# A change to a kernel

A Trainium2 kernel in raw Bass. Each change is traced through the code before it is run; then its result is given, and at the end why.

## The inputs

From the reference program:

~~~python
D_MODEL = 1024
BATCH = 1
SEQ = 256
DEPTH = 2
F32 = jnp.float32
EPS = 1e-6
MEM_LEN = 256
MAX_POS_OFFSET = 1024
SSM_WIDTH = 512
SSM_GROUP = 16
SSM_GROUPS = SSM_WIDTH // SSM_GROUP
SSM_STATE = 64
DT_MIN = 1e-3
DT_MAX = 1e-1
ATT_HEAD_DIM = 64
ATT_SLOTS = 4
DIL_PAIRS = ((128, 1), (512, 4), (2048, 16))
N_DIL = len(DIL_PAIRS)
ATT_HEADS = ATT_SLOTS * N_DIL
ATT_WIDTH = ATT_HEADS * ATT_HEAD_DIM
ATT_OUT = ATT_SLOTS * ATT_HEAD_DIM
BLOCK = 128
ROPE_THETA = 10000.0
X_HEADS = 4
X_HEAD_DIM = 128
X_WIDTH = X_HEADS * X_HEAD_DIM
N_BRANCH = 3
IN_COLS = SSM_WIDTH + 3 * ATT_WIDTH + X_WIDTH + N_BRANCH * D_MODEL
D_FF = 2816
N_EXPERTS = 8
TOP_K = 2
D_FF_EXPERT = 3584
N_DENSE = (DEPTH + 1) // 2
N_MOE = DEPTH // 2
kernel_name = 'hybrid_s5_dilated_memory_moe_block'
~~~

The reference program's inputs, by name, type and shape:

~~~text
x: float32 [1, 256, 1024]
mem: float32 [1, 256, 1024]
positions: int32 [1, 256]
norm_mix: float32 [2, 1024]
w_in: float32 [2, 1024, 6400]
ssm_a_re: float32 [2, 32, 64]
ssm_a_im: float32 [2, 32, 64]
ssm_log_dt: float32 [2, 32]
ssm_b_re: float32 [2, 32, 64, 16]
ssm_b_im: float32 [2, 32, 64, 16]
ssm_c_re: float32 [2, 32, 16, 64]
ssm_c_im: float32 [2, 32, 16, 64]
ssm_d: float32 [2, 512]
ssm_w_glu: float32 [2, 512, 1024]
w_ssm_out: float32 [2, 512, 1024]
att_q_norm: float32 [2, 64]
att_k_norm: float32 [2, 64]
w_att_out: float32 [2, 256, 1024]
norm_mem: float32 [2, 1024]
w_mem_kv: float32 [2, 1024, 1024]
mem_q_norm: float32 [2, 128]
mem_k_norm: float32 [2, 128]
w_mem_out: float32 [2, 512, 1024]
w_o: float32 [2, 1024, 1024]
norm_ffn: float32 [2, 1024]
ffn_w_gate: float32 [1, 1024, 2816]
ffn_w_up: float32 [1, 1024, 2816]
ffn_w_down: float32 [1, 2816, 1024]
moe_w_router: float32 [1, 1024, 8]
moe_w_gate: float32 [1, 8, 1024, 3584]
moe_w_up: float32 [1, 8, 1024, 3584]
moe_w_down: float32 [1, 8, 3584, 1024]
~~~

## The kernel

This version passes the check below. Parts that the changes do not touch are left out, as marked.

~~~python
import math
from contextlib import ExitStack
import numpy as np
import concourse.bass as bass
from concourse import mybir
F32 = mybir.dt.float32
F32R = mybir.dt.float32r
I32 = mybir.dt.int32
ALU = mybir.AluOpType
ACT = mybir.ActivationFunctionType
AX = mybir.AxisListType
P = 128
BANK = 512
# ... lines 14 to 21 left out
def decoder_trunk(nc, x_in, mem_in, positions, norm_mix, w_in, a_re, a_im, log_dt, b_re, b_im,
# ... lines 23 to 25 left out
    _, SEQ, D = x_in.shape
    MEM = mem_in.shape[1]
    L = norm_mix.shape[0]
    C = SEQ // P
    KD = D // P
# ... lines 31 to 41 left out
    SPAN = 128
# ... lines 43 to 50 left out
    NE = router.shape[2]
# ... lines 52 to 54 left out
    KT = TILE // BANK
# ... lines 56 to 58 left out
    KV_TILES, IN_FULL = 4, COLS // BANK
    MIX_TILES = KV_TILES + 2 * IN_FULL + 1 + 2 + 2 + 1 + 2 + 4
    NF = FF // 256
    FFN_TILES = 3 * NF
# ... lines 63 to 68 left out
    def sem(name):
        if name not in sems:
            sems[name] = ctx.enter_context(nc.semaphore(name))
        return sems[name]
    def buffers(stack):
        return lambda name, shape, dt=F32: stack.enter_context(nc.sbuf_tensor(name, shape, dt))
    with ctx:
        sb = buffers(ctx)
        ps = ctx.enter_context(nc.psum_tensor("ps", [P, 8, BANK], F32))
# ... lines 78 to 83 left out
        h_hi = renamed("h_hi", [P, C, D], F32R)
# ... lines 85 to 90 left out
        with ExitStack() as idle_ring:
            aT_last = buffers(idle_ring)("aT_last", [P, 2, BANK], F32R)
            h_lo = buffers(idle_ring)("h_lo", [P, C, D], F32R)
            xe = buffers(idle_ring)("xe", [P, KD, 2 * P])
# ... lines 95 to 97 left out
        ones = sb("ones", [P, P])
        before = sb("before", [P, P])
        ramp_i = sb("ramp_i", [P, SEQ], I32)
        ramp = sb("ramp", [P, SEQ])
# ... lines 102 to 104 left out
        gains = par[:, 0:3 * L * KD].rearrange("p (i l k) -> p i l k", i=3, l=L)
        dsk = par[:, 3 * L * KD:3 * L * KD + L * KS].rearrange("p (l q) -> p l q", l=L)
        gmq = par[:, NPAR - 2 * L:NPAR].rearrange("p (g l) -> p l g", g=2)
        ss = sb("ss", [P, 4])
        rs = sb("rs", [P, 4])
# ... lines 110 to 182 left out
        ffn = ExitStack()
        fb = buffers(ffn)
        hi = fb("hi", [P, H, TILE], F32R)
        lo = fb("lo", [P, H, TILE], F32R)
        aT_hi = fb("aT_hi", [P, BANK], F32R)
        aT_lo = fb("aT_lo", [P, BANK], F32R)
        gate_act = fb("gate_act", [P, BANK])
        act_out = fb("act_out", [P, BANK])
        dense_only = ExitStack()
# ... lines 192 to 198 stand in the diff
        y_lo = fb("y_lo", [P, D], F32R)
        disp_plain = renamed("disp_plain", [P, C, 2, P], F32)
        disp = fb("disp", [P, C, 2, P], F32R)
        dispT = fb("dispT", [P, C * P], F32R)
# ... lines 203 to 209 stand in the diff
        most = fb("most", [P, 1], I32)
        ffn.close()
        TURNS = MOE_TILES // RM
        def expert_tile(p):
            return ring_e[:, p % RM, :] if p % RM < RM - 1 else hT[:].rearrange("p k t -> p (k t)")
# ... lines 215 to 217 left out
        def spread(a, axis, n):
            a = a.unsqueeze(axis)
            shape = list(a.shape)
            shape[axis] = n
            return a.to_broadcast(shape)
# ... lines 223 to 278 left out
        COL_TILES = 2 + IN_FULL + 1 + 2 + 1 + 3 * 2 + 2
# ... lines 280 to 303 left out
            return sem(name), count + l * {"columns_done": COL_TILES}.get(name, MIDDLE)
# ... lines 305 to 323 left out
        def batches_to(l, name):
            n = KD // 2 + l * sum(b for _, b in BATCHES)
            for key, b in BATCHES:
                n += 0 if l > 0 and key in ("ssm", "b", "b2", "c") else b
                if key == name:
                    return n
# ... lines 330 to 360 left out
                        sp.wait_ge(sem(name), count + (0 if n < BASE[1] + R else {"columns_done": COL_TILES}.get(name, MIDDLE)))
# ... lines 362 to 439 left out
            sp.wait_ge(sem("routed"), 1)
# ... lines 441 to 449 left out
        def _(pool):
            built = sem("pool_chain")
            n = [0]
            def chain(ins):
                n[0] += 1
                ins.then_inc(built, 1)
                pool.wait_ge(built, n[0])
# ... lines 457 to 524 left out
            for c in range(C):
                chain(nc.gpsimd.memset(gmask(c, 0), 0.0))
                chain(nc.gpsimd.affine_select(out=gmask(c, 0), in_=gmask(c, 0), compare_op=ALU.is_ge, fill=NEG,
                                              base=SPAN - c * P, pattern=[[1, (c + 1) * P]], channel_multiplier=-1))
            pool.wait_ge(sem("grid_ready"), 1)
            for c in range(C):
                for g in range(NG):
                    last = nc.gpsimd.affine_select(out=gmask(c, g), in_=gmask(c, g), compare_op=ALU.is_ge, fill=NEG,
                                                   base=c * P, pattern=[[-1, (c + 1) * P]], channel_multiplier=1)
# ... lines 534 to 544 left out
            rsqrt_mean(rs[:, 0:C], ss[:, 0:C], D, (sem("mem_squared"), 1), sem("mem_rs"))
            for l in range(L):
                if l == 0:
                    second_input(0)
                rsqrt_mean(rs[:, 2:2 + C], ss[:, 2:2 + C], D, (sem("x_squared"), 2 * l + 1), sem("x_rs"))
# ... lines 550 to 552 left out
                for v in range(NV):
                    if l == 0 and v == 1:
                        pool.wait_ge(sem("rope_ready"), 1)
                        pool.wait_ge(params, 16 * 2 * L)
# ... lines 557 to 560 left out
                    if v == 3 and l == 0:
                        pool.wait_ge(sem("qk_squared"), 1)
                        chain(nc.gpsimd.tensor_scalar(flat(rqk), flat(rqk), 1.0 / HD, EPS, ALU.mult, ALU.add))
                        for heads, done in ((slice(0, HEADS), "q_rs"), (slice(HEADS, 2 * HEADS), "qk_rs")):
                            nc.gpsimd.tensor_tensor(rqk2[:, :, heads], rqk[:, :, heads],
                                                    half_neg[:, 0:C * HEADS].rearrange("p (c h) -> p c h", c=C),
                                                    ALU.pow).then_inc(sem(done), 1)
# ... lines 568 to 570 left out
                        continue
                    w = wv[v % 2]
                    pool.wait_ge(sem("states_turned"), NV * l + v + 1)
                    nc.gpsimd.tensor_tensor(w[:, :, 0, :], wc[:, :, 0, :], wp[:, :, 1, :], ALU.subtract)
                    nc.gpsimd.tensor_tensor(w[:, :, 1, :], wc[:, :, 1, :], wp[:, :, 0, :], ALU.add).then_inc(
# ... lines 576 to 581 stand in the diff
                    ssm_zeros(1)
                    second_input(1)
                    second_output(1)
                    rotary_gains(1)
        @block.tensor
        def _(pe):
# ... lines 588 to 615 left out
            def part(n, i, tiles, lhs, k_tile, width=BANK, between=None):
                pair = 2 * (acc[0] % 2)
                if acc[0] >= 2 and i == 0:
                    pe.wait_ge(sem("columns_used"), acc[0] - 1)
                w_hi, w_lo = split_weights(n + i, width, 1)
                for c in range(C):
# ... lines 622 to 628 left out
                                             first, end)
                    if c == 0 and between is not None:
                        between()
                if i < tiles - 1:
                    last.then_inc(sem("middle_tiles_used"), 1)
# ... lines 634 to 640 stand in the diff
                w_hi, w_lo = split_weights(n + 2 * i + half)
                for c in range(C):
                    for k in range(KT):
# ... lines 644 to 649 stand in the diff
            def block_pairs(src, k0, k1, wait):
                for k in range(k0, k1, 2):
                    batch([src[:, c, (k + i) * P:(k + i + 1) * P] for i in range(2) for c in range(C)], wait)
            def mixer(l):
# ... lines 654 to 672 left out
                block_pairs(x, 0, KD, (sem("x_loaded"), 16) if l == 0 else (sem("x_ready"), 1))
# ... lines 674 to 678 left out
                pe.wait_ge(sem("transposed_used"), batches_to(l, "h"))
# ... lines 680 to 693 left out
                    pe.wait_ge(sem("columns_used"), acc[0])
# ... lines 695 to 712 left out
                def rotated_input(v):
# ... lines 714 to 719 left out
                    for r in range(2):
                        col = SEQ + r * HALF
                        for late in range(2):
                            for s, j in enumerate(visit_groups(v)):
                                o = 32 * s
                                u = step_of(uT[o:o + 32, j // 4, :], "p (k m) -> p m k")
                                if late:
                                    last = nc.tensor.matmul(ps[:, 4 + s, col + 1:col + HALF], bT2[o:o + 32, j // 4, r, :],
                                                            u[:, 1, 0:HALF - 1], start=False, stop=True,
                                                            skip_group_check=True)
# ... lines 730 to 733 left out
                def direct_output(v):
                    if v < NV - 1:
                        pe.wait_ge(sem("bu_used"), NV * l + v + 2)
                    nc.tensor.matmul(step_of(ps[:, 6 + v % 2, 0:SEQ], "p (k m) -> p m k")[:, 1, :], mT[:, v, :],
                                     step_of(uT[:, v, :], "p (k m) -> p m k")[:, 1, :], start=True, stop=False,
                                     skip_group_check=True)
# ... lines 740 to 779 left out
                    head_blocks(z, MQ0, XH, (sem("columns_used"), all_columns))
# ... lines 781 to 827 left out
                        pe.wait_ge(sem("columns_used"), acc[0] - 1)
# ... lines 829 to 838 left out
                        last.then_inc(sem("columns_done"), 1)
# ... lines 840 to 862 left out
                            pe.wait_ge(sem("columns_used"), acc[0] - 1)
# ... lines 864 to 870 left out
                            last.then_inc(sem("columns_done"), 1)
                            narrow = narrow_rows(0)
                        elif t == "out":
                            pe.wait_ge(sem("columns_used"), COL_TILES * l + SOUT_COL)
# ... lines 875 to 885 left out
                pe.wait_ge(sem("transposed_used"), batches_to(l, "att_out"))
                w_hi, w_lo = split_weights(n + 2, D)
                for half in range(2):
                    pair = 2 * (acc[0] % 2)
                    pe.wait_ge(sem("columns_used"), acc[0] - 1)
# ... lines 891 to 897 left out
                    last.then_inc(sem("columns_done"), 1)
                pe.wait_ge(sem("transposed_used"), batches_to(l, "mem_out"))
                part(n + 3, 0, 1, omT, KS)
                part(n + 4, 0, 1, omT, KS, between=lambda: block_pairs(merged, 0, KT, (sem("merged_ready"), 2 * l + 1)))
                n += 5
                pe.wait_ge(sem("transposed_used"), batches_to(l, "mem_out") + 2)
                out_half_part(n, 0, 0)
                block_pairs(merged, KT, KD, (sem("merged_ready"), 2 * l + 2))
# ... lines 906 to 912 stand in the diff
                return (hi[:, m % H, :].rearrange("p (k n) -> p k n", n=width),
                        lo[:, m % H, :].rearrange("p (k n) -> p k n", n=width))
            def dense():
                def hidden(m, half, shift=0, between=None, bank=0):
# ... lines 917 to 952 left out
                hidden(0, 0, between=lambda: block_pairs(x, KT, KD, (sem("x_mixed"), 1)))
# ... lines 954 to 983 left out
                step(NF - 1, 3 * (NF - 2), NF)
                down(NF, FFN_TILES - 1, 0, False, True, lhs=(end_hi, end_lo))
            def experts():
                def keep_busy(count):
# ... lines 988 to 1017 stand in the diff
                            for c in range(C):
                                last = nc.tensor.matmul(o, part_[:, c, k * P:(k + 1) * P],
                                                        disp[:, c].rearrange("p i s -> p (i s)"),
                                                        start=i == 0 and c == 0, stop=i == 1 and c == C - 1,
                                                        skip_group_check=True)
                    last.then_inc(sem("gathered"), 1)
                def hidden(bank, m, shift, expert_=None):
                    for i in range(2):
                        if expert_ is not None:
                            pe.wait_ge(sem("xe_ready"), 2 * expert_ + 1 + i)
# ... lines 1028 to 1061 left out
                def expert(pair, odd, last_one):
# ... lines 1063 to 1072 left out
                    def step(f, shift, first, between=None, gathers=None):
# ... lines 1074 to 1076 left out
                        if gathers == 1:
                            pe.wait_ge(sem("xe_scaled"), 2 * pair + 3)
# ... lines 1079 to 1092 left out
                    for c, half in ADD_BY_HALVES if last_one else ADD_BY_ROWS:
                        if (c, half) == (0, 0) and last_one:
                            pe.wait_ge(sem("y_half_ready"), e // NE + 1)
                        elif c == 0 and half == (1 if last_one else 0):
                            pe.wait_ge(sem("y_ready"), e + 1)
                        t = slice(c * P, (c + 1) * P)
                        o = ps[:, ADD_BANKS[2 * c + half], :]
                        d = slice(half * BANK, (half + 1) * BANK)
                        nc.tensor.matmul(o, dispT[:, t], y_hi[:, d], start=True, stop=False)
                        nc.tensor.matmul(o, dispT[:, t], y_lo[:, d], start=False, stop=True).then_inc(
# ... lines 1103 to 1121 stand in the diff
                    else:
                        gather(pair0, 0)
                        gather(pair0, 1, 4)
                    gate_first(2 * pair0)
                    if pair0 == 0:
                        for p in range(NE // 2 - 1):
                            expert(p, 0, False)
                            expert(p, 1, False)
                    else:
                        with pe.Fori(0, NE // 2 - 1) as p:
                            expert(p + pair0, 0, False)
                            expert(p + pair0, 1, False)
                    expert(NE // 2 - 1 + pair0, 0, False)
                    expert(NE // 2 - 1 + pair0, 1, True)
                one_pass(0)
                pe.wait_ge(sem("routed"), 1)
# ... lines 1138 to 1146 left out
        def _(act):
            emptied = [0]
            cols = [0]
# ... lines 1150 to 1175 left out
                act.wait_ge(sem("columns_done"), cols[0] + 1)
# ... lines 1177 to 1188 left out
                last.then_inc(sem("columns_used"), 1)
            def sum_squares(slot, src, done, junk=h):
                for c in range(C):
                    last = nc.scalar.activation(junk[:, c, 0:D], src[:, c, :], ACT.Square,
                                                accum_out=ss[:, slot + c:slot + c + 1])
                last.then_inc(sem(done), 1)
# ... lines 1195 to 1216 left out
            def mixer(l):
                if l > 0:
                    act.wait_ge(sem("x_ready"), l)
                if l == 0:
# ... lines 1221 to 1223 left out
                    for q in range(0, KD, 2):
# ... lines 1225 to 1228 left out
                        for i in range(2):
                            last = nc.scalar.activation(xT_hi[:, q + i, :], b[:, i * SEQ:(i + 1) * SEQ], ACT.Copy,
                                                        scale=gains[:, 1, 0, q + i:q + i + 1])
# ... lines 1232 to 1244 left out
                def input_transposed():
                    for q in range(0, KD, 2):
                        act.wait_ge(sem("transposed"), emptied[0] + 1)
                        b = ps[:, 4 + emptied[0] % 4, :]
                        for i in range(2):
                            last = nc.scalar.activation(in_hi[:, q + i, :], b[:, i * SEQ:(i + 1) * SEQ], ACT.Copy,
                                                        scale=gains[:, 0, l, q + i:q + i + 1])
# ... lines 1252 to 1255 left out
                    act.wait_ge(sem("columns_done"), cols[0] + 1)
# ... lines 1257 to 1260 left out
                    last.then_inc(sem("columns_used"), 1)
# ... lines 1262 to 1347 left out
                        act.wait_ge(sem("columns_used"), cols[0])
# ... lines 1349 to 1401 left out
                for s in range(UNITS + 2):
# ... lines 1403 to 1413 left out
                    elif s < UNITS:
                        c, hd = (s - ATT_UNITS) // 2, (s - ATT_UNITS) % 2 * 2
                        act.wait_ge(sem("max_ready"), UNITS * l + s + 1)
                        for i in range(2):
                            last = nc.scalar.activation(
                                pr[:, s % 2, i * MEM:(i + 1) * MEM], ps[:, 4, i * MEM:(i + 1) * MEM], ACT.Exp,
                                scale=scale_mq[:, c, hd + i:hd + i + 1], bias=rm[:, 0, c, hd + i:hd + i + 1],
                                accum_out=rm[:, 1, c, hd + i:hd + i + 1])
# ... lines 1422 to 1428 left out
                                act.wait_ge(sem("columns_done"), cols[0] + 1)
                                act.wait_ge(sem("columns_used"), cols[0])
                                pair = 2 * (cols[0] % 2)
                                nc.scalar.activation(sig, ps[:, pair:pair + 2, :], ACT.Sigmoid).then_inc(
                                    sem("columns_used"), 1)
                            cols[0] += 1
                        elif t == "transposes":
                            act.wait_ge(sem("columns_done"), cols[0] + 1)
# ... lines 1437 to 1441 left out
                            act.wait_ge(sem("columns_used"), cols[0])
# ... lines 1443 to 1451 left out
                act.wait_ge(sem("columns_used"), COL_TILES * l + FIRST_OUT)
# ... lines 1453 to 1483 left out
            def dense():
                def split(m, shift, after=True, pair=None):
                    n = MIX_TILES + m
                    up = None if pair is None else (up_full[n % R], 16 * pair)
                    hi_part(ring[:, n % R, :], (full[n % R], 16 * (n // R + 1 + shift)), m, 3 * shift, after, up)
                for half in range(2):
                    act.wait_ge(sem("columns_done"), COL_TILES - 1 + half)
                    split(half, 0, False, 1)
                    for q in range(half * KT, (half + 1) * KT, 2):
                        act.wait_ge(sem("transposed"), emptied[0] + 1)
                        b = ps[:, 4 + emptied[0] % 4, :]
                        for i in range(2):
                            last = nc.scalar.activation(hT_hi[:, q + i, :], b[:, i * SEQ:(i + 1) * SEQ], ACT.Copy,
                                                        scale=gains[:, 2, 0, q + i:q + i + 1])
                        last.then_inc(sem("hT_hi_ready"), 1)
                        emptied[0] += 1
                act.wait_ge(sem("x_mixed"), 1)
                load_rates(nc.scalar, 1)
                sum_squares(2, x, "x_squared")
                def silu(gate_done, bank=0):
                    act.wait_ge(sem("split_used"), gate_done)
                    for c in range(C):
                        o = slice(c * 256, (c + 1) * 256)
                        last = nc.scalar.activation(gate_act[:, o], ps[:, bank + c, 0:256], ACT.Silu,
                                                    scale=rs[:, 2 + c:3 + c])
# ... lines 1509 to 1556 left out
                split(FFN_TILES - 1, 0)
                act_hi(NF, end_hi)
                for i in range(2):
                    act.wait_ge(sem("split_used"), FFN_TILES - 2 + i)
                    weights_high(1)
            def experts():
# ... lines 1563 to 1586 stand in the diff
                    nc.scalar.activation(xe_hi[:, k], xe[:, k, odd * P:(odd + 1) * P], ACT.Copy).then_inc(
                        sem("xe_hi_ready"), 1)
                def expert(pair, odd, last_one):
                    e = 2 * pair + odd
                    a0 = NF + NFE * e
                    s0 = MOE_TILES * e
                    M = FFN_TILES
# ... lines 1594 to 1597 left out
                    def act_hi(a, down_done, dst=aT_hi):
                        act.wait_ge(sem("actT_done"), a)
                        act.wait_ge(sem("split_used"), down_done)
                        nc.scalar.activation(dst[:, 0:BANK], ps[:, 2, :], ACT.Copy).then_inc(sem("aT_hi_ready"), 1)
# ... lines 1602 to 1623 left out
                    if last_one:
                        rest = slice(BANK, D)
                        act.wait_ge(sem("y_half_done"), e // NE + 1)
                        nc.scalar.activation(y_hi[:, 0:BANK], ps[:, 4, :], ACT.Copy).then_inc(sem("y_half_hi_ready"), 1)
                    act.wait_ge(sem("split_used"), M + s0 + MOE_TILES)
                    nc.scalar.activation(y_hi[:, rest], flat_banks(4, 2)[:, rest], ACT.Copy).then_inc(
                        sem("y_hi_ready"), 1)
                    if not last_one:
                        split(2, e + 1)
                def one_pass(pair0):
                    base = 2 * pair0
# ... lines 1635 to 1642 stand in the diff
                    expert(NE // 2 - 1 + pair0, 0, False)
                    expert(NE // 2 - 1 + pair0, 1, True)
                one_pass(0)
                act.wait_ge(sem("routed"), 1)
                busiest = act.value_load(most[0:1, 0:1])
                with act.If(busiest > P):
                    one_pass(NE // 2)
# ... lines 1650 to 1654 left out
        def _(dve):
            done = sem("vector_chain")
            n = [0]
            V = nc.vector
            def chain(ins):
                n[0] += 1
                ins.then_inc(done, 1)
                dve.wait_ge(done, n[0])
# ... lines 1663 to 1892 left out
                    dve.wait_ge(sem("columns_used"), COL_TILES * l + 2 + (3, 4)[i])
# ... lines 1894 to 1927 left out
            def attention(l):
# ... lines 1929 to 1941 left out
                for s in range(UNITS + 2):
# ... lines 1943 to 1977 left out
                        dve.wait_ge(sem("columns_used"), COL_TILES * l + VALUE_COL - 1)
                        dve.wait_ge(sem("columns_done"), COL_TILES * l + VALUE_COL)
                        pair = 2 * ((VALUE_COL - 1) % 2)
                        V.tensor_tensor(sout, ps[:, pair:pair + 2, :], sig, ALU.mult).then_inc(sem("columns_used"), 1)
                        dve.wait_ge(sem("columns_used"), COL_TILES * l + VALUE_COL)
                        V.memset(stat[:, 0, 3:4], 0.0).then_inc(sem("glu_done"), 1)
                    if s >= 1 and FILL[s - 1][0] == "transposes":
                        dve.wait_ge(sem("soT_hi_ready"), l + 1)
                        pair = 2 * ((SOUT_COL - 1) % 2)
                        V.tensor_tensor(flat(soT_lo), ps[:, pair:pair + 2, :].rearrange("p b n -> p (b n)"),
                                        flat(soT_hi).bitcast(F32), ALU.subtract).then_inc(sem("columns_used"), 1)
            cols = [0]
            def gate_of(b, half):
                return z[:, :, GATE0 + b * D + half * BANK:GATE0 + b * D + (half + 1) * BANK]
            def gated(b, half):
                dve.wait_ge(sem("columns_done"), cols[0] + 1)
# ... lines 1994 to 1996 left out
                V.tensor_tensor(dst, ps[:, pair:pair + 2, :], g, ALU.mult).then_inc(sem("columns_used"), 1)
                cols[0] += 1
            def add_branch(b, half):
                o = slice(half * BANK, (half + 1) * BANK)
                dve.wait_ge(sem("columns_used"), cols[0])
# ... lines 2002 to 2006 left out
            def residual(l, half):
                dve.wait_ge(sem("columns_done"), cols[0] + 1)
                pair = 2 * (cols[0] % 2)
                o = slice(half * BANK, (half + 1) * BANK)
                cols[0] += 1
                V.tensor_tensor(x[:, :, o], ps[:, pair:pair + 2, :], x[:, :, o], ALU.add).then_inc(
# ... lines 2013 to 2018 stand in the diff
                operand_low(oT, 0, 2, batches_to(l, "mem_qk"))
                dve.wait_ge(sem("ssm_gate_ready"), l + 1)
                gated(0, 0)
                operand_low(omT, 0, XH, batches_to(l, "att_out"))
# ... lines 2023 to 2042 left out
            def lo_part(src, m, shift):
                dve.wait_ge(sem("hi_ready"), m + 1 + shift)
                last = V.tensor_tensor(lo[:, m % H, :], src, hi[:, m % H, :].bitcast(F32), ALU.subtract)
                last.then_inc(sem("lo_ready"), 1)
# ... lines 2047 to 2054 left out
            def dense():
                def split(m, shift):
                    n_ = MIX_TILES + m
                    lo_part(ring[:, n_ % R, :], m, 3 * shift)
# ... lines 2059 to 2114 left out
                split(FFN_TILES - 1, 0)
                act_low(NF, end_hi, end_lo)
                weights_low(1, 2)
                dve.wait_ge(sem("split_used"), FFN_TILES)
                for c in range(C):
                    last = V.tensor_tensor(x[:, c, :], ps[:, 4 + 2 * c:6 + 2 * c, :].rearrange("p b n -> p (b n)"),
                                           x[:, c, :], ALU.add)
# ... lines 2122 to 2135 stand in the diff
                other = spread(lg[:], 2, NE)
                for c in range(C):
                    V.tensor_tensor(cmp_[:, 1, c], other[:, c], mine[:, c], ALU.is_equal)
                for c in range(C):
                    last = V.tensor_tensor(cmp_[:, 0, c], other[:, c], mine[:, c], ALU.is_gt)
# ... lines 2141 to 2172 stand in the diff
            def experts():
                route()
# ... lines 2175 to 2188 stand in the diff
                    V.tensor_tensor(xe_lo[:, k], xe[:, k, odd * P:(odd + 1) * P], xe_hi[:, k].bitcast(F32),
                                    ALU.subtract).then_inc(sem("xe_ready"), 1)
                def split(p, e):
                    lo_part(expert_tile(p), FFN_TILES + p, MOE_TILES * e)
                def add_rows(e_here, e, order=ADD_BY_ROWS):
                    dve.wait_ge(sem("added"), 4 * e + 1)
                    for i, (c, half) in enumerate(order):
                        o = slice(half * BANK, (half + 1) * BANK)
                        dve.wait_ge(sem("combined"), 4 * e + i + 1)
                        V.scalar_tensor_tensor(x[:, c, o], ps[:, ADD_BANKS[2 * c + half], :],
                                               gate[:, c, bass.ds(e_here, 1)], x[:, c, o], ALU.mult,
                                               ALU.add).then_inc(sem("added"), 1)
                def expert(e_here, pair, odd, first_one, last_one):
# ... lines 2202 to 2214 left out
                    if ahead_:
                        dve.wait_ge(sem("gathered"), 2 * pair + 2)
# ... lines 2217 to 2238 left out
                    if last_one:
                        rest = slice(BANK, D)
                        dve.wait_ge(sem("y_half_hi_ready"), e // NE + 1)
                        V.tensor_tensor(y_lo[:, 0:BANK], y[:, 0:BANK], y_hi[:, 0:BANK].bitcast(F32),
                                        ALU.subtract).then_inc(sem("y_half_ready"), 1)
                    dve.wait_ge(sem("y_hi_ready"), e + 1)
                    V.tensor_tensor(y_lo[:, rest], y[:, rest], y_hi[:, rest].bitcast(F32),
                                    ALU.subtract).then_inc(sem("y_ready"), 1)
# ... lines 2247 to 2249 left out
                        split(2, e + 1)
                def one_pass(pair0):
                    base = 2 * pair0
                    dispatch(0)
# ... lines 2254 to 2267 stand in the diff
                        expert(2 * p, p + pair0, 0, False, False)
# ... lines 2269 to 2276 stand in the diff
                    V.tensor_scalar(slot_of[:], slot_of[:], float(P), None, ALU.subtract).then_inc(sem("slots_moved"), 1)
                    dve.wait_ge(sem("slots_moved"), 1)
                    one_pass(NE // 2)
                    V.memset(rstat[:, 0:1], 0.0).then_inc(sem("x_final"), 1)
# ... lines 2281 to 2311 left out
~~~

## The check

Each version is built for the chip and then run in the instruction-level simulator with its race detector on. The run must end, and the outputs must be finite and agree with the reference within bounds. A version can fail by a data race, a semaphore race, a deadlock, NaN or inf, wrong values, a read of memory that it has not written, or a refusal by the build. The simulator fills memory that was never written with NaN and refuses most reads of bytes that still belong to an earlier tile.

## Change 1, to the kernel above

~~~diff
--- before.py
+++ after.py
@@ -192,7 +192,10 @@
         hT_hi = buffers(dense_only)("hT_hi", [P, KD, SEQ], F32R)
         hT_lo = buffers(dense_only)("hT_lo", [P, KD, SEQ], F32R)
         dense_only.close()
-        fb("idle", [P, KD, P])
+        before_r = fb("before_r", [P, P], F32R)
+        ones_r = fb("ones_r", [P, P], F32R)
+        slot_ramp = fb("slot_ramp", [P, P])
+        fb("idle", [P, KD - 3, P])
         xe_hi = fb("xe_hi", [P, KD, P], F32R)
         xe_lo = fb("xe_lo", [P, KD, P], F32R)
         y_hi = fb("y_hi", [P, D], F32R)
@@ -203,7 +206,8 @@
         lg = fb("lg", [P, C, NE])
         cmp_ = fb("cmp", [P, 2, C, NE, NE])
         tie = fb("tie", [P, NE, NE])
-        sel = fb("sel", [P, C, NE])
+        sel = fb("sel", [P, C, NE], F32R)
+        rank = fb("rank", [P, C, NE])
         gate = fb("gate", [P, C, NE])
         slot_of = fb("slot_of", [P, C, NE + 1])
         rstat = fb("rstat", [P, 8])
@@ -576,6 +580,9 @@
                         sem("states_ready"), 1)
                 rsqrt_mean(flat(scale_mq), rm[:, 0].rearrange("p c h -> p (c h)"), 1, (sem("mq_squared"), l + 1),
                            sem("mq_rs"), XD * EPS)
+                if l == L - 1:
+                    pool.wait_ge(sem("x_squared"), 2 * L)
+                    chain(nc.gpsimd.tensor_tensor(ss[:, 2:2 + C], ss[:, 2:2 + C], ss[:, 0:C], ALU.add))
                 rsqrt_mean(rs[:, 2:2 + C], ss[:, 2:2 + C], D, (sem("x_squared"), 2 * l + 2), sem("x_rs"))
                 if l == 0:
                     load_matrices(nc.gpsimd, 1)
@@ -634,7 +641,7 @@
                 else:
                     acc[0] += 1
                     last.then_inc(sem("columns_done"), 1)
-            def out_half_part(n, i, half, between=None):
+            def out_half_part(n, i, half, between=None, rows_done=None):
                 if i == 0:
                     pe.wait_ge(sem("columns_used"), acc[0] + half - 1)
                 pair = 2 * ((acc[0] + half) % 2)
@@ -644,6 +651,8 @@
                         kk, t = i * KT + k, slice(c * P, (c + 1) * P)
                         last = split_product(ps[:, pair + c, :], xT_hi[:, kk, t], xT_lo[:, kk, t], w_hi[:, k, :],
                                              w_lo[:, k, :], kk == 0, kk == KD - 1)
+                    if c == 0 and rows_done is not None:
+                        last.then_inc(rows_done, 1)
                     if c == 0 and between is not None:
                         between()
                 last.then_inc(sem("middle_tiles_used" if i == 0 else "columns_done"), 1)
@@ -906,7 +915,8 @@
                 out_half_part(n, 0, 1)
                 pe.wait_ge(sem("transposed_used"), batches_to(l, "merged"))
                 out_half_part(n, 1, 0)
-                out_half_part(n, 1, 1, between=lambda: block_pairs(x, 0, KT, (sem("x_half_ready"), l + 1)))
+                out_half_part(n, 1, 1, between=lambda: block_pairs(x, 0, KT, (sem("x_half_ready"), l + 1)),
+                              rows_done=sem("first_rows_mixed") if l > 0 else None)
                 acc[0] += 2
             def split_tile(m, width, shift=0):
                 pe.wait_ge(sem("lo_ready"), m + 1 + shift)
@@ -988,30 +998,35 @@
                     for _ in range(count):
                         nc.tensor.matmul(ps[:, 2, 0:P], ident[:], ident[:], start=True, stop=True)
                 pe.wait_ge(sem("router_loaded"), 16)
-                for half in range(2):
-                    if half == 1:
-                        block_pairs(x, KT, KD, (sem("x_mixed"), 2))
-                        keep_busy(4)
-                    pe.wait_ge(sem("transposed_used"), batches_to(1, "ffn") - 2 + 2 * half)
-                    if half == 0:
-                        pe.wait_ge(sem("columns_used"), COL_TILES * L - 1)
+                def logits(k0, k1):
                     for c in range(C):
-                        for k in range(half * KT, (half + 1) * KT):
+                        for k in range(k0, k1):
                             last = nc.tensor.matmul(ps[:, LOGIT_BANKS[c], 0:NE], hT[:, k, c * P:(c + 1) * P],
                                                     rt[:, k, :], start=k == 0, stop=k == KD - 1, skip_group_check=True)
+                    return last
+                pe.wait_ge(sem("transposed_used"), batches_to(1, "ffn") - 2)
+                pe.wait_ge(sem("columns_used"), COL_TILES * L - 1)
+                logits(0, KT)
+                for q in range(2):
+                    block_pairs(x, KT + 2 * q, KT + 2 * q + 2, (sem("x_last_parts"), q + 1))
+                for q in range(2):
+                    pe.wait_ge(sem("transposed_used"), batches_to(1, "ffn") - 1 + q)
+                    last = logits(KT + 2 * q, KT + 2 * q + 2)
                 last.then_inc(sem("logits_done"), 1)
-                keep_busy(8)
+                keep_busy(4)
+                pe.wait_ge(sem("places_operands_ready"), 1)
                 pe.wait_ge(sem("selected"), 1)
-                nc.tensor.matmul(ps[:, 3, 0:NE], before[:], sel[:, 0, :], start=True, stop=True)
-                nc.tensor.matmul(ps[:, 3, NE:2 * NE], before[:], sel[:, 1, :], start=True, stop=False)
-                nc.tensor.matmul(ps[:, 3, NE:2 * NE], ones[:], sel[:, 0, :], start=False, stop=True)
-                nc.tensor.matmul(ps[:, 3, 2 * NE:3 * NE], ones[:], sel[:, 0, :], start=True, stop=False)
-                nc.tensor.matmul(ps[:, 3, 2 * NE:3 * NE], ones[:], sel[:, 1, :], start=False,
+                nc.tensor.matmul(ps[:, 3, 0:NE], before_r[:], sel[:, 0, :], start=True, stop=True)
+                nc.tensor.matmul(ps[:, 3, NE:2 * NE], before_r[:], sel[:, 1, :], start=True, stop=False)
+                nc.tensor.matmul(ps[:, 3, NE:2 * NE], ones_r[:], sel[:, 0, :], start=False,
+                                 stop=True)
+                nc.tensor.matmul(ps[:, 3, 2 * NE:3 * NE], ones_r[:], sel[:, 0, :], start=True, stop=False)
+                nc.tensor.matmul(ps[:, 3, 2 * NE:3 * NE], ones_r[:], sel[:, 1, :], start=False,
                                  stop=True).then_inc(sem("places_done"), 1)
-                keep_busy(6)
+                keep_busy(4)
                 def gather(pair, half, bank=6):
                     pe.wait_ge(sem("dispatch_ready"), pair + 1)
-                    pe.wait_ge(sem("h_ready"), 1)
+                    pe.wait_ge(sem("h_ready"), C)
                     for k in range(half * KT, (half + 1) * KT):
                         o = ps[:, bank + k % KT // 2, k % 2 * 2 * P:(k % 2 + 1) * 2 * P]
                         for i, part_ in enumerate((h_hi, h_lo)):
@@ -1103,19 +1118,19 @@
                             sem("combined"), 1)
                 def first_gather():
                     pe.wait_ge(sem("dispatch_ready"), 1)
-                    pe.wait_ge(sem("h_hi_ready"), 1)
-                    for i, part_ in enumerate((h_hi, h_lo)):
-                        if i == 1:
-                            pe.wait_ge(sem("h_ready"), 1)
-                        for k in range(KD):
-                            o = ps[:, 6 - k // KT * 2 + k % KT // 2, k % 2 * 2 * P:(k % 2 + 1) * 2 * P]
+                    pe.wait_ge(sem("h_hi_ready"), C)
+                    for half in range(2):
+                        for i, part_ in enumerate((h_hi, h_lo)):
                             for c in range(C):
-                                last = nc.tensor.matmul(o, part_[:, c, k * P:(k + 1) * P],
-                                                        disp[:, c].rearrange("p i s -> p (i s)"),
-                                                        start=i == 0 and c == 0 and k % 2 == 0,
-                                                        stop=i == 1 and c == C - 1, skip_group_check=True)
-                            if i == 1 and k % KT == KT - 1:
-                                last.then_inc(sem("gathered"), 1)
+                                if i == 1 and half == 0:
+                                    pe.wait_ge(sem("h_ready"), c + 1)
+                                for k in range(half * KT, (half + 1) * KT):
+                                    o = ps[:, 6 - 2 * half + k % KT // 2, k % 2 * 2 * P:(k % 2 + 1) * 2 * P]
+                                    last = nc.tensor.matmul(o, part_[:, c, k * P:(k + 1) * P],
+                                                            disp[:, c].rearrange("p i s -> p (i s)"),
+                                                            start=i == 0 and c == 0 and k % 2 == 0,
+                                                            stop=i == 1 and c == C - 1, skip_group_check=True)
+                        last.then_inc(sem("gathered"), 1)
                 def one_pass(pair0):
                     if pair0 == 0:
                         first_gather()
@@ -1563,24 +1578,41 @@
                 def split(p, e):
                     hi_part(expert_tile(p), (full_e[p % RM], 16 * (TURNS * e + p // RM + 1)), FFN_TILES + p,
                             MOE_TILES * e)
+                nc.scalar.activation(before_r[:], before[:], ACT.Copy)
+                nc.scalar.activation(ones_r[:], ones[:], ACT.Copy).then_inc(sem("places_operands_ready"), 1)
+                act.wait_ge(sem("columns_done"), COL_TILES * L - 1)
+                split(0, 0)
+                def half_squares(half, done):
+                    o = slice(half * BANK, (half + 1) * BANK)
+                    for c in range(C):
+                        last = nc.scalar.activation(h[:, c, o], x[:, c, o], ACT.Square,
+                                                    accum_out=ss[:, 2 * half + c:2 * half + c + 1])
+                    last.then_inc(sem(done), 1)
                 for q in range(0, KT, 2):
                     from_batch(pairs(hT, q, lambda k: gains[:, 2, 1, k:k + 1]))
-                act.wait_ge(sem("columns_done"), COL_TILES * L)
-                split(0, 0)
+                act.wait_ge(sem("x_half_ready"), L)
+                half_squares(0, "x_half_squared")
                 for q in range(KT, KD, 2):
                     from_batch(pairs(hT, q, lambda k: gains[:, 2, 1, k:k + 1]))
-                act.wait_ge(sem("x_mixed"), L)
-                sum_squares(2, x, "x_squared")
-                split(1, 0)
+                act.wait_ge(sem("x_last_parts"), 2)
+                half_squares(1, "x_squared")
                 act.wait_ge(sem("x_rs"), 2 * L)
                 for c in range(C):
-                    last = nc.scalar.activation(h_hi[:, c, :], x[:, c, :], ACT.Copy, scale=rs[:, 2 + c:3 + c])
-                last.then_inc(sem("h_hi_ready"), 1)
+                    nc.scalar.activation(h_hi[:, c, :], x[:, c, :], ACT.Copy, scale=rs[:, 2 + c:3 + c]).then_inc(
+                        sem("h_hi_ready"), 1)
+                act.wait_ge(sem("columns_done"), COL_TILES * L)
+                split(1, 0)
                 act.wait_ge(sem("logits_ready"), 1)
                 for c in range(C):
                     last = nc.scalar.activation(lg[:, c, :], lg[:, c, :], ACT.Exp, scale=rs[:, 2 + c:3 + c])
                 last.then_inc(sem("routes_exp"), 1)
-                split(2, 0)
+                def first_high(half):
+                    act.wait_ge(sem("gathered"), half + 1)
+                    for k in range(half * KT, (half + 1) * KT):
+                        o = k % 2 * 2 * P
+                        nc.scalar.activation(xe_hi[:, k], ps[:, 6 - 2 * half + k % KT // 2, o:o + P], ACT.Copy,
+                                             scale=gains[:, 2, 1, k:k + 1]).then_inc(
+                                                 sem("xe_hi_ready" if k % KT == KT - 1 else "first_xe_hi_ready"), 1)
                 def gathered_high(pair, odd, half):
                     k = slice(half * KT, (half + 1) * KT)
                     act.wait_ge(sem("xe_scaled"), 2 * pair + 1 + half)
@@ -1635,8 +1667,12 @@
                     if base:
                         for i in range(3):
                             split(i, base)
-                    for half in range(2):
-                        gathered_high(pair0, 0, half)
+                        for half in range(2):
+                            gathered_high(pair0, 0, half)
+                    else:
+                        first_high(0)
+                        split(2, 0)
+                        first_high(1)
                     for p in range(NE // 2 - 1):
                         expert(p + pair0, 0, False)
                         expert(p + pair0, 1, False)
@@ -2013,6 +2049,15 @@
                     sem("columns_used"), 1)
                 dve.wait_ge(sem("columns_used"), cols[0])
                 V.memset(mark[:], 0.0).then_inc(sem("x_mixed" if half else "x_half_ready"), 1)
+            def last_residual():
+                pair = 2 * (cols[0] % 2)
+                dve.wait_ge(sem("first_rows_mixed"), 1)
+                V.tensor_tensor(x[:, 0, BANK:D], ps[:, pair, :], x[:, 0, BANK:D], ALU.add)
+                dve.wait_ge(sem("columns_done"), cols[0] + 1)
+                for q in range(2):
+                    o = slice(q * BANK // 2, (q + 1) * BANK // 2)
+                    xo = x[:, 1, BANK:D][:, o]
+                    V.tensor_tensor(xo, ps[:, pair + 1, o], xo, ALU.add).then_inc(sem("x_last_parts"), 1)
             def merge(l):
                 cols[0] = COL_TILES * l + FIRST_OUT
                 weights_low(l)
@@ -2122,14 +2167,14 @@
                 last.then_inc(sem("x_ready"), 1)
                 dve.wait_ge(sem("x_ready"), 1)
             def route():
-                for c in range(1):
-                    V.memset(slot_of[:], -1.0)
+                V.memset(slot_of[:], 0.0)
+                V.tensor_scalar(slot_ramp[:], ramp[:, 0:P], 1.0, None, ALU.add)
                 V.memset(tie[:], 0.0)
                 chain(V.memset(rstat[:], 0.0))
                 for e in range(1, NE):
                     last = V.memset(tie[:, e, 0:e], 1.0)
-                residual(1, 1)
                 lo_part(expert_tile(0), FFN_TILES, 0)
+                last_residual()
                 dve.wait_ge(sem("logits_done"), 1)
                 chain(V.tensor_copy(lg[:], ps[:, LOGIT_BANKS[0]:LOGIT_BANKS[0] + C, 0:NE]))
                 mine = spread(lg[:], 3, NE)
@@ -2141,32 +2186,31 @@
                 chain(last)
                 chain(V.tensor_tensor(cmp_[:, 1], cmp_[:, 1], spread(tie[:], 1, C), ALU.mult))
                 chain(V.tensor_tensor(cmp_[:, 0], cmp_[:, 0], cmp_[:, 1], ALU.add))
-                chain(V.tensor_reduce(sel[:], cmp_[:, 0], AX.X, ALU.add))
-                last = V.tensor_scalar(sel[:], sel[:], 2.0, None, ALU.is_lt)
-                last.then_inc(sem("selected"), 1)
+                chain(V.tensor_reduce(rank[:], cmp_[:, 0], AX.X, ALU.add))
+                V.tensor_scalar(sel[:], rank[:], 2.0, None, ALU.is_lt).then_inc(sem("selected"), 1)
                 dve.wait_ge(sem("selected"), 1)
                 chain(V.tensor_reduce(rstat[:, 0:2], lg[:], AX.X, ALU.max))
                 V.tensor_tensor(lg[:], lg[:], spread(rstat[:, 0:2], 2, NE), ALU.subtract).then_inc(
                     sem("logits_ready"), 1)
+                normed_rows_low(0)
                 dve.wait_ge(sem("places_done"), 1)
-                where = slot_of[:, :, 0:NE]
-                chain(V.tensor_scalar(where, ps[:, 3, 0:C * NE].rearrange("p (c e) -> p c e", c=C), 1.0, None, ALU.add))
-                chain(V.tensor_tensor(where, where, sel[:], ALU.mult))
-                chain(V.tensor_scalar(where, where, 1.0, None, ALU.subtract))
+                chain(V.scalar_tensor_tensor(out=slot_of[:, :, 0:NE],
+                                             in0=ps[:, 3, 0:C * NE].rearrange("p (c e) -> p c e", c=C), scalar=1.0,
+                                             in1=sel[:].bitcast(F32), op0=ALU.add, op1=ALU.mult))
+            def busiest_expert():
+                dve.wait_ge(sem("places_done"), 1)
                 chain(V.tensor_reduce(rstat[:, 4:5], ps[:, 3, 2 * NE:3 * NE], AX.X, ALU.max))
-                last = V.tensor_copy(most[:], rstat[:, 4:5])
-                last.then_inc(sem("routed"), 1)
+                V.tensor_copy(most[:], rstat[:, 4:5]).then_inc(sem("routed"), 1)
                 V.memset(rstat[:, 5:6], 0.0).then_inc(sem("added"), 1)
-            def normed_rows_low():
+            def normed_rows_low(c):
                 dve.wait_ge(sem("x_rs"), 2 * L)
-                dve.wait_ge(sem("h_hi_ready"), 1)
-                for c in range(C):
-                    last = V.scalar_tensor_tensor(out=h_lo[:, c, :], in0=x[:, c, :], scalar=rs[:, 2 + c:3 + c],
-                                                  in1=h_hi[:, c, :].bitcast(F32), op0=ALU.mult, op1=ALU.subtract)
-                last.then_inc(sem("h_ready"), 1)
+                dve.wait_ge(sem("h_hi_ready"), c + 1)
+                V.scalar_tensor_tensor(out=h_lo[:, c, :], in0=x[:, c, :], scalar=rs[:, 2 + c:3 + c],
+                                       in1=h_hi[:, c, :].bitcast(F32), op0=ALU.mult, op1=ALU.subtract).then_inc(
+                                           sem("h_ready"), 1)
             def route_weights():
                 dve.wait_ge(sem("routes_exp"), 1)
-                chain(V.tensor_tensor(gate[:], lg[:], sel[:], ALU.mult))
+                chain(V.tensor_tensor(gate[:], lg[:], sel[:].bitcast(F32), ALU.mult))
                 chain(V.tensor_reduce(rstat[:, 2:4], gate[:], AX.X, ALU.add))
                 chain(V.reciprocal(rstat[:, 2:4], rstat[:, 2:4]))
                 chain(V.tensor_tensor(gate[:], gate[:], spread(rstat[:, 2:4], 2, NE), ALU.mult))
@@ -2175,14 +2219,30 @@
                 def dispatch(e):
                     for i in range(2):
                         for c in range(C):
-                            last = V.tensor_scalar(disp[:, c, i, :], ramp[:, 0:P], slot_of[:, c, bass.ds(e + i, 1)], None,
-                                                   ALU.is_equal)
+                            last = V.tensor_scalar(disp[:, c, i, :], slot_ramp[:], slot_of[:, c, bass.ds(e + i, 1)],
+                                                   None, ALU.is_equal)
                     last.then_inc(sem("dispatch_ready"), 1)
                 def scale_gathered(pair, half, bank=6):
                     k = slice(half * KT, (half + 1) * KT)
                     dve.wait_ge(sem("gathered"), 2 * pair + 1 + half)
                     V.tensor_tensor(xe[:, k], ps[:, bank:bank + 2, :].rearrange("p b (k t) -> p (b k) t", t=2 * P),
                                     spread(gains[:, 2, 1, k], 2, 2 * P), ALU.mult).then_inc(sem("xe_scaled"), 1)
+                def first_low(half):
+                    for k in range(half * KT, (half + 1) * KT):
+                        if k % KT == KT - 1:
+                            dve.wait_ge(sem("xe_hi_ready"), half + 1)
+                        else:
+                            dve.wait_ge(sem("first_xe_hi_ready"), (KT - 1) * half + k % KT + 1)
+                        o = k % 2 * 2 * P
+                        last = V.scalar_tensor_tensor(out=xe_lo[:, k], in0=ps[:, 6 - 2 * half + k % KT // 2, o:o + P],
+                                                      scalar=gains[:, 2, 1, k:k + 1], in1=xe_hi[:, k].bitcast(F32),
+                                                      op0=ALU.mult, op1=ALU.subtract)
+                    last.then_inc(sem("xe_ready"), 1)
+                def first_odd(half):
+                    k = slice(half * KT, (half + 1) * KT)
+                    b = ps[:, 6 - 2 * half:8 - 2 * half, :].rearrange("p b (k t) -> p (b k) t", t=2 * P)
+                    V.tensor_tensor(xe[:, k, P:2 * P], b[:, :, P:2 * P], spread(gains[:, 2, 1, k], 2, P),
+                                    ALU.mult).then_inc(sem("xe_scaled"), 1)
                 def gathered_low(e, odd, half):
                     k = slice(half * KT, (half + 1) * KT)
                     dve.wait_ge(sem("xe_hi_ready"), 2 * e + 1 + half)
@@ -2254,14 +2314,19 @@
                     if base:
                         for i in range(3):
                             split(i, base)
+                        for half in range(2):
+                            scale_gathered(pair0, half, 6 - 2 * half)
+                            gathered_low(base, 0, half)
                     else:
-                        normed_rows_low()
+                        normed_rows_low(1)
+                        split(1, 0)
+                        first_low(0)
+                        first_low(1)
+                        split(2, 0)
+                        for half in range(2):
+                            first_odd(half)
+                        busiest_expert()
                         route_weights()
-                    for half in range(2):
-                        scale_gathered(pair0, half, 6 - 2 * half)
-                        gathered_low(base, 0, half)
-                        if not base:
-                            lo_part(expert_tile(1 + half), FFN_TILES + 1 + half, 0)
                     expert(0, pair0, 0, True, False)
                     expert(1, pair0, 1, False, False)
                     with dve.Fori(1, NE // 2 - 1) as p:
@@ -2269,8 +2334,8 @@
                         expert(2 * p + 1, p + pair0, 1, False, False)
                     expert(NE - 2, NE // 2 - 1 + pair0, 0, False, False)
                     expert(NE - 1, NE // 2 - 1 + pair0, 1, False, True)
+                one_pass(0)
                 dve.wait_ge(sem("routed"), 1)
-                one_pass(0)
                 busiest = dve.value_load(most[0:1, 0:1])
                 with dve.If(busiest > P):
                     dve.wait_ge(sem("stored"), 16 * 2)
~~~

### Trace

1. Hunks in order.
- Allocation: `idle` shrinks by three P-wide rows. `before_r`, `ones_r` (F32R) and `slot_ramp` take them, in the bytes freed by `dense_only.close()`.
- `sel` becomes F32R; new `rank`.
- Pool: at l = L-1 it waits `x_squared` 2L and adds `ss[:, 0:C]` into `ss[:, 2:2+C]`.
- PE: `out_half_part` gains `rows_done`, with `first_rows_mixed` for l > 0.
- PE `experts`: logits in three parts, waits on `x_last_parts`, `places_operands_ready`; bank 3 matmuls in F32R; `gather` waits `h_ready` C.
- PE `first_gather`: half-major order, banks 6,7 then 4,5.
- ACT: copies into `before_r`/`ones_r`, `half_squares`, per-row `h_hi_ready`, `first_high` reading PSUM.
- ACT `one_pass`: `first_high` in pass 0.
- DVE: `last_residual`, `slot_ramp`, `rank`, `busiest_expert`, `normed_rows_low(c)`, `first_low`, `first_odd`; `routed` wait moved after `one_pass(0)`.

2. Constants: D = 1024, P = 128, KD = 8, C = 2, L = 2, NE = 8. `out_half_part` uses `kk = i * KT + k` over two tiles up to KD-1, so KT = 4.

3. Space: 3 × 512 B plus (KD-3) × 512 B equals the old KD × 512 B, so `xe_hi` onward keep their addresses until `rank`, which adds 2 × 8 × 4 = 64 B.

4. Question: do ACT and DVE touch one PSUM bank together in `first_high` and `first_low`? For half 0 the bank is `6 - 2*half + k % KT // 2`, with `o = k % 2 * 2 * P`:
- k=0: bank 6, columns 0:128
- k=1: bank 6, columns 256:384
- k=2: bank 7, columns 0:128
- k=3: bank 7, columns 256:384

ACT waits only `act.wait_ge(sem("gathered"), half + 1)` and then issues four activations back to back. The k=0 activation increments `first_xe_hi_ready` to 1.

5. DVE `first_low(0)`, k=0: `dve.wait_ge(sem("first_xe_hi_ready"), (KT - 1) * half + k % KT + 1)` = 1. It then reads `ps[:, 6, 0:128]` as `in0`. At that moment ACT's k=1 activation reads `ps[:, 6, 256:384]`, on all 128 partitions. ACT has no wait between k=0 and k=1, and DVE waits for value 1, not 2. The two reads of bank 6 are unordered. For k=1 DVE waits 2 and reads bank 6 while ACT is on bank 7, which is clean. For k=2 DVE waits 3 and reads bank 7 while ACT's k=3 also reads bank 7, which is unordered. Half 1 repeats this: k=4 waits 4 on bank 4 against ACT's k=5, and k=6 waits 6 on bank 5 against k=7.

6. Does read against read on disjoint columns count? The Trainium skill, page "PSUM — Partial Sum Buffer", states that any two different engines on one bank and quadrant at once raise a collision. That includes a ScalarE read with a VectorE read, and disjoint columns of the bank. In the passing code only DVE read these banks (`scale_gathered`), while ACT read `xe` from SBUF. DVE runs `normed_rows_low(1)` and `split(1, 0)` first and may arrive late, but lateness is not an ordering. `split(1, 0)` waits on `hi_ready` from ACT's `split(1, 0)`, which precedes `first_high(0)`, so it orders nothing after ACT's k=1. The bank conflict stands on the printed lines.

7. Earlier place, `last_residual`: DVE reads `ps[:, pair, :]` after `first_rows_mixed`, incremented on the last c=0 product into bank `pair`. PE then writes bank `pair + 1` and the transposes of `between`, which ACT reads from `4 + emptied % 4`. `pair` is 0 or 2, so those banks differ. Bank `pair + 1` is read after `columns_done`. That suspicion closes on the two waits.

8. The first add of `last_residual`, into `x[:, 0, BANK:D]`, carries no increment. PE's `block_pairs(x, 4, 6, (x_last_parts, 1))` reads both rows of `x`, and ACT's `half_squares(1)` waits `x_last_parts` 2. Both rely on a later DVE instruction's increment covering an earlier one. The PSUM page gives the VectorE queue as strict FIFO. The Trainium skill does not say that completion follows it, so this is a possible weakness, not a shown fault. The same form applies to `slot_ramp` and the `slot_of` memset, followed by `chain(V.memset(rstat[:], 0.0))`, and to `before_r`, followed by the `ones_r` increment.

9. Overlay: `before_r`, `ones_r` and `slot_ramp` occupy the first 1536 B of `hT_hi`, last read by dense matmuls. ACT's dense ends with `act.wait_ge(sem("split_used"), FFN_TILES - 2 + i)`, and DVE's with `split_used` FFN_TILES; both precede `experts`. What else overlays those bytes in `mixer(1)` is in lines left out.

10. Removed waits. `residual(1, 1)` took with it a `columns_used` increment (value COL_TILES·L), an `x_mixed` increment and two DVE waits. The printed waits on `x_mixed` 2 are both removed; remaining printed waits on `x_mixed` ask for 1. PE's printed wait asks `COL_TILES * L - 1`, which the half-0 residual reaches. Other waiters may be in lines left out.

11. Logits against banks: `logits(0, KT)` follows `out_half_part(n, 1, 1)` on PE and waits `columns_used` COL_TILES·L-1, as before. If `LOGIT_BANKS` are the half-0 pair, they are released by that wait; the definition is left out. `keep_busy(4)` writes bank 2 after the logits matmuls, which waited on `transposed_used` downstream of `x_last_parts` 2. Bank 3 is written after `selected`, which follows `last_residual` on DVE.

12. Squares: `half_squares(0)` writes `ss[:, 0:2]` after `x_half_ready` 2, and `half_squares(1)` writes `ss[:, 2:4]` and increments `x_squared`. The count stays at 4 = 2L. Pool waits 4, adds, chains, and `rsqrt_mean` waits 4 again. `ss[:, 0:2]` is covered only through ACT's later increment, the form of step 8. The sum equals the full row's squares.

13. Slots: `slot_of` = (place + 1) × sel, compared with `slot_ramp` = 1..128. Unselected entries are 0 and match nothing. In pass two, subtracting 128 maps place 128 to 1 and unselected entries to -128. Values agree. Each new DVE instruction has one PSUM input.

14. Bank 3: the `first_mm` matmul into `2*NE:3*NE` clears bits, not data. `places_done` sits on the last matmul, and the page "TensorE: Matmul & The Clock Gate" states matmuls end in program order. `busiest_expert` now reads bank 3 after `first_odd`, while PE is released by `xe_ready` to run `gate_first`. Which banks `hidden` writes there is left out, so no verdict is drawn.

15. `first_gather`: half 0 opens banks 6 and 7 at k=0 and k=2 with `start`; k=1 and k=3 find cleared bits and overwrite. Waits `h_hi_ready` 2, then `h_ready` 1 and 2, match `normed_rows_low(0)` and `(1)`. `gathered` reaches 1, then 2. Cycle check: `normed_rows_low(0)` needs `h_hi_ready` 1, which needs `x_rs` 4, `x_squared` 4 and `x_last_parts` 2, all earlier on DVE. `xe_hi_ready`, `xe_ready` and `xe_scaled` each gain 2, as before. `routed` is incremented inside `one_pass(0)`, before its wait.

16. Weighing: counts, values and cycles close on the printed lines. The unordered ACT and DVE reads of banks 6, 7, 4 and 5 exist in the wait structure on every schedule, first at `first_low(0)` k=0 against `first_high(0)` k=1. The same-engine coverage of steps 8 and 12 is only possible and is of the same kind. The forecast is a data race through a PSUM bank conflict, with a pass left open if read against read goes unflagged.

Verdict before the run: it fails with a data race (chance of passing: 35 in 100).

### Result

The version failed with a data race.

~~~text
PsumBankConflict: PSUM bank conflict (core 0): DVE READ(ps) and the earlier Activation READ(ps) both use PSUM bank 6, partitions 0-31, and nothing orders them: the earlier instruction is Activation instruction #740 and engine DVE is only synchronized with Activation instructions through #739.
Prior Instruction I-12778 : ACT Activation out=[dt.float32r@xe_hi_set+128:[[1024, 128], [1, 128]]] in=[dt.float32@ps_set+3328:[[4096, 128], [1, 128]], 0, dt.float32@par_set+41:[[60, 128], [1, 1]], 0] func=ActivationFunctionType.Copy  update:S[first_xe_hi_ready]++1
Current Instruction I-16992 : DVE TensorScalarPtr wait:S[first_xe_hi_ready]>=1 out=[dt.float32r@xe_lo_set:[[1024, 128], [1, 128]]] in=[dt.float32@ps_set+3072:[[4096, 128], [1, 128]], dt.float32@par_set+40:[[60, 128], [1, 1]], dt.float32@xe_hi_set:[[1024, 128], [1, 128]]] op0=AluOpType.mult reverse0=False op1=AluOpType.subtract reverse1=False apply_transpose=False is_tensor_scalar_addr=False is_scalar_tensor_tensor=True is_tensor_tensor_scan=False negate_second_output=False 
~~~

## Trying a fix

Step 5 found this: DVE I-16992 (`first_low`, k=0, bank 6, `first_xe_hi_ready` >= 1) against ACT I-12778, #740 (`first_high`, k=1). A repair must order DVE after both ACT reads of a bank; k=2 and half 1 repeat the slip, and the waits in `first_low` cover all four banks.

~~~diff
--- before.py
+++ after.py
@@ -2230,8 +2230,8 @@
                 def first_low(half):
                     for k in range(half * KT, (half + 1) * KT):
-                        if k % KT == KT - 1:
+                        if k % KT >= KT - 2:
                             dve.wait_ge(sem("xe_hi_ready"), half + 1)
                         else:
-                            dve.wait_ge(sem("first_xe_hi_ready"), (KT - 1) * half + k % KT + 1)
+                            dve.wait_ge(sem("first_xe_hi_ready"), (KT - 1) * half + 2)
                         o = k % 2 * 2 * P
                         last = V.scalar_tensor_tensor(out=xe_lo[:, k], in0=ps[:, 6 - 2 * half + k % KT // 2, o:o + P],
~~~

DVE now waits for counts 2 and 5 of `first_xe_hi_ready` on banks 6 and 4, and 1 and 2 of `xe_hi_ready` on banks 7 and 5, so both ACT reads of a bank come first. ACT reaches these counts without `first_low`; no count or space changes. The remaining risk is a second fault, chiefly `busiest_expert` reading bank 3 after `xe_ready` has released PE, whose banks are left out. A pass is likelier than not. Chance of passing: 72 in 100.

The patched version passed the check.

The pass confirms the diagnosis; it was not run on a chip. The patch cures the fault: DVE enters each bank after both ACT reads, and still works one bank while ACT reads the next. It gives up only the overlap within a bank, which was the fault. "A repair must order DVE after both" is too strong: ACT's second read could wait for DVE's first. The feared `busiest_expert` conflict was not reported. The claim that ACT reaches the counts without `first_low` also rested on `hi_part`, which `split(2, 0)` calls between the two halves and whose body is left out; the run ended without a deadlock.

## Why change 1 failed

The deciding rule comes from the Trainium skill, "PSUM — Partial Sum Buffer": two engines may not use one bank and quadrant at once, even read against read on disjoint columns. Before the change, only DVE's `scale_gathered` read the gathered rows from PSUM; ACT read `xe` in SBUF.

By that page a chip is harmed whenever the reads overlap: an error status, and readers that mostly get some wrong data (not run).

The trace in hindsight. Steps 5 and 6 decided it; banks and wait values recount correctly.

Step 6, "only DVE read these banks", holds only for the gathered rows: ACT reads `ps[:, 4 + emptied[0] % 4, :]` for transposes. Step 15, "all earlier on DVE", is false: `x_squared` comes from ACT, `x_rs` from Pool, only `x_last_parts` from DVE. Step 13's "one PSUM input" should be at most one: `normed_rows_low` reads none.

Steps 7, 9, 10, 11 and 14 leaned on left-out lines. The message settles step 16's doubt: read against read is flagged. The patched version keeps the lines doubted in steps 8, 12 and 14; the simulator accepts them, which settles nothing about the chip.

To carry over. When a change lets two engines work on one PSUM result slice by slice, map each access to its bank and 32-partition quadrant. Check that a wait orders every two accesses by different engines to the same bank and quadrant, reads included, in either order and whatever columns they use.
